# A change to a kernel

A Trainium2 kernel in raw Bass. Each change is traced through the code before it is run; then its result is given, and at the end why.

## The inputs

From the reference program:

~~~python
D_MODEL = 1024
BATCH = 1
SEQ = 256
DEPTH = 2
N_A = DEPTH // 2
N_B = DEPTH - N_A
D_FF = 2816
D_RNN = 1280
N_GATE_BLOCKS = 5
GATE_BW = D_RNN // N_GATE_BLOCKS
CONV_WIDTH = 4
LRU_C = 8.0
N_HEADS = 16
HEAD_DIM = D_MODEL // N_HEADS
DILATION_PAIRS = ((128, 1), (512, 4), (2048, 16))
N_GROUPS = len(DILATION_PAIRS)
DEEPNORM_ALPHA = float((2 * DEPTH) ** 0.25)
DEEPNORM_BETA = float((8 * DEPTH) ** -0.25)
LN_EPS = 1e-5
NEG_INF = -1e30
N_META = 16
CHUNK = 128
PAD = (-N_META) % CHUNK
RET_HEADS = 4
RET_DK = 48
RET_DV = 96
RET_QK = RET_HEADS * RET_DK
RET_W = RET_HEADS * RET_DV
POOL_WINDOWS = (2, 4, 8, 16)
POOL_GROUP = 64
POOL_W = len(POOL_WINDOWS) * POOL_GROUP
FOX_HEADS = 6
FOX_DH = 64
FOX_W = FOX_HEADS * FOX_DH
D_MIX = RET_W + POOL_W + FOX_W
IN_SPLITS = (RET_QK, RET_QK, RET_W, RET_W, POOL_W, FOX_W, FOX_W, FOX_W, FOX_HEADS)
D_IN = sum(IN_SPLITS)
D_FF_2 = -(-8 * D_MODEL // (3 * 256)) * 256
ROPE_BASE = 10000.0
NEG_INF_2 = -1e30
def setup_inputs(seed=0):
    out = dict(first_inputs(seed))
    for name, value in second_inputs(seed + 1).items():
        if name != "x":
            out[name + "_2"] = value
    return out
def setup_inputs(seed=0):
    import zlib
    import numpy as np
    out = dict(_drawn_inputs(seed))
    spreads = {}
    factors = {'rg_conv_b': 5.294,
     'rg_gate_b': 8.0,
     'ln_emb_g_2': 5.212,
     'ln_emb_b_2': 5.05,
     'ret_gn_g_2': 8.0,
     'ln1_g_2': 3.87,
     'ln1_b_2': 3.765,
     'ln2_g_2': 4.111,
     'ln2_b_2': 3.903}
    for name, (base, spread) in spreads.items():
        noise = np.random.default_rng([zlib.crc32(name.encode()), seed]).standard_normal(out[name].shape)
        drawn = base * np.exp(spread * noise) if base else spread * noise
        out[name] = __import__('jax').numpy.asarray(drawn.astype(out[name].dtype))
    for name, factor in factors.items():
        out[name] = (out[name] * factor).astype(out[name].dtype)
    return out
~~~

## The kernel

This version passes the check below. Parts that the changes do not touch are left out, as marked.

~~~python
import numpy as np
import concourse.bass as bass
from concourse import mybir
P = 128
D = 1024
KD = D // P
SEQ = 256
META = 16
TOK = SEQ + META
FF = 2816
KF = FF // P
HALF_F = KF // 2
# ... lines 13 to 29 left out
TOKEN_TILES = (slice(0, P), slice(P, SCORES))
# ... lines 31 to 110 left out
def build(nc, x_in, meta_in, par_in, con_in, bias_in, con2_in, poolw_in, weights, out):
# ... lines 112 to 121 left out
    def place(name, free, dtype=fp32):
        t = nc.alloc_sbuf_tensor_at(name, [P, *free], dtype, offset=cursor[0])
        cursor[0] += -(-4 * int(np.prod(free)) // 32) * 32
# ... lines 125 to 141 left out
    ident, ones_d, of_head = con[:, 0:P], con[:, P:2 * P], con[:, 2 * P:3 * P]
# ... lines 143 to 145 left out
    sums = place("sums", [2, TOK])
# ... lines 147 to 153 left out
    prod = place("prod", [2, TOK])
# ... lines 155 to 218 left out
    rot = place("rot", [4, TOK])
    assert cursor[0] <= hlo_at + KF * TOK * 4
    cursor[0] = rot_at
    sqh = place("sqh", [RET_TILES, TOK])
    cursor[0] = rot_in_at
    vr_tok = place("vr_tok", [3, RET_HEADS * RET_DV])
    assert cursor[0] <= rot_at
    psum = nc.psum_tensor("psum", [P, 8, 512], fp32)
    ps = psum.__enter__()
    sems = []
    def sem(name):
        s = nc.semaphore(name)
        sems.append(s)
        return s.__enter__()
    x_landed = [sem(f"x_landed{i}") for i in range(2)]
    par_landed = sem("par_landed")
    inputs_in = sem("inputs_in")
    zeros = sem("zeros")
    bias_landed = sem("bias_landed")
    con2_landed = sem("con2_landed")
    raw_landed = [sem(f"raw_landed{i}") for i in range(SLOTS)]
    w_hi_done = sem("w_hi_done")
    w_lo_done = sem("w_lo_done")
    chunk_used = sem("chunk_used")
    acc_free = sem("acc_free")
    x_hi_done = sem("x_hi_done")
    x_ready = sem("x_ready")
    ax_done = sem("ax_done")
    gate_done = sem("gate_done")
    small_out = sem("small_out")
    gate_whole = sem("gate_whole")
    up_whole = sem("up_whole")
    prod_done = sem("prod_done")
    half_added = sem("half_added")
    h_hi_done = sem("h_hi_done")
    h_ready = sem("h_ready")
    mean_done = sem("mean_done")
    shift_done = sem("shift_done")
# ... lines 257 to 262 stand in the diff
    value_means = sem("value_means")
    stat_done = sem("stat_done")
    msq_done = sem("msq_done")
    sq_done = sem("sq_done")
    var_ready = sem("var_ready")
    std_done = sem("std_done")
    rstd_done = sem("rstd_done")
    spread = sem("spread")
    xn_done = sem("xn_done")
    y_done = sem("y_done")
    out_landed = sem("out_landed")
    dve_step = sem("dve_step")
    act_step = sem("act_step")
    ser_e = sem("ser_e")
    spc_done = sem("spc_done")
    u_raw = sem("u_raw")
    pad_zero = sem("pad_zero")
    conv_done = sem("conv_done")
    u_hi_done = sem("u_hi_done")
    u_ready = sem("u_ready")
    tanh_done = sem("tanh_done")
    iu_done = sem("iu_done")
    dec_done = sem("dec_done")
    a2_done = sem("a2_done")
    v_arg = sem("v_arg")
    v_root = sem("v_root")
    gelu_done = sem("gelu_done")
    rg_prod = sem("rg_prod")
    rg_hi = sem("rg_hi")
    rg_ready = sem("rg_ready")
    vT_done = sem("vT_done")
    v_copied = sem("v_copied")
    round_scored = sem("round_scored")
    round_biased = sem("round_biased")
    scored = sem("scored")
    biased = sem("biased")
    nmax_done = sem("nmax_done")
    probs = sem("probs")
# ... lines 301 to 344 left out
            full = start
        for s in range(SLOTS * full, count):
            body(s // SLOTS, s % SLOTS)
    def at(st, i, j):
        return SLOTS * i + (st.n0 + j), (st.n0 + j) % SLOTS, i + (st.n0 + j) // SLOTS
    def ahead(st, i, j):
        cols = st.cols
        if isinstance(i, int) and SLOTS * i + j + AHEAD >= st.chunks:
            if st.next is None:
                return None
            cols = st.next.cols
        return *at(st, i, j + AHEAD), cols
    def early_split(st, i, j):
        return (st.name == "o" or st.name.startswith("mixo")) and isinstance(i, int) and SLOTS * i + j < 2
    norms = [("out0", SEQ, "x"), ("rg_out", SEQ, "x"), ("out1", SEQ, "x"), ("out2", SEQ, "x"),
             ("o", SEQ, "x"), ("out3", SEQ, "y"), ("emb", TOK, "x"), ("mixo0", TOK, "x"),
             ("out4", TOK, "x"), ("mixo1", SEQ, "x"), ("out5", SEQ, "y")]
    norm_no = {name: n for n, (name, _, _) in enumerate(norms)}
    version, versions = {"start": 0}, 1
    for name, _, kind in norms:
        if kind == "x":
            version[name] = versions
            versions += 1
    tok0 = lambda T: TOK - T
    x_of = {}
    now = "start"
    for st in stages:
        x_of[st.name] = version[now]
        if st.name in norm_no:
            now = st.name if st.name in version else "emb"
    tokens = {st.name: SEQ if st.n0 < by_name["mix0"].n0 or st.n0 > by_name["mix1"].n0 else TOK for st in stages}
    h_at = lambda st: META if st.name == "mixo1" else 0
    token_starts = lambda T: [tok0(T) + min(t * P, T - P) for t in range(-(-T // P))]
    two_banks = lambda s: s % 2
    round_bank = lambda n, e: 2 + 2 * (n % 2) + e
    mix_evicted = lambda st, kind, n: st.u0 + MIX_SLOT[kind, n] + 1
    decayed = lambda h: s_fox[:, h, 0:KEYS_ALL] if h < 2 else pT_fox[:, h - 2, :]
# ... lines 382 to 387 stand in the diff
    acc = lambda bank, T: ps[:, bank, 0:T]
    two_parts = lambda st: st.name[:-1] in ("in", "out") and tokens[st.name] == SEQ
    part = lambda bank, n: ps[:, bank, SEQ * n:SEQ * (n + 1)]
    halves_added = {f: sum(KD - 1 for g in range(f) if tokens[f"out{g}"] == SEQ) for f in range(6)}
    pairs_apart = {f: sum(KF for g in range(f) if tokens[f"in{g}"] == SEQ) for f in range(6)}
    h_base = [KF * f for f in range(6)]
    @block.sync
    def _(sp):
        def load(st, i, j, first=False):
            n, slot, _ = at(st, i, j)
            if not first:
                sp.wait_ge(w_lo_done, n - SLOTS + 1)
            sp.dma_start(raw[slot][:, 0:st.cols], weights[st.name][SLOTS * i + j]).then_inc(raw_landed[slot], 16)
        for st in stages:
            start = 0
            if st.n0 == 0:
                for j in range(SLOTS):
                    load(st, 0, j, first=True)
                    if j < 2:
                        half = slice(KD // 2 * j, KD // 2 * (j + 1))
                        sp.dma_start(r[:, half, META:TOK], x_in[:, half, :]).then_inc(x_landed[j], 16)
                    if j == 1:
                        sp.dma_start(par[:, :], par_in).then_inc(par_landed, 16)
                sp.dma_start(con[:, :], con_in).then_inc(inputs_in, 16)
                sp.dma_start(r[:, :, 0:META], meta_in).then_inc(inputs_in, 16)
                start = 1
            if st.name == "in1":
                sp.wait_ge(rg_ready, len(H_PARTS))
                sp.dma_start(dist[:, :, :], bias_in).then_inc(bias_landed, 16)
            if st.name == "in3":
                sp.wait_ge(at_ready, PAIRS)
                for j in range(SLOTS):
                    load(st, 0, j)
                    part = slice(N_B * j // SLOTS, N_B * (j + 1) // SLOTS)
                    sp.dma_start(con2[:, part], con2_in[:, part]).then_inc(con2_landed, 16)
                sp.dma_start(poolw[:, :, :, ], poolw_in).then_inc(con2_landed, 16)
                start = 1
            full = st.chunks // SLOTS
# ... lines 426 to 438 left out
    def _(pe):
        def products(slot, tile, hi, lo, bank, T, start, stop, rows=P):
            w = slice(tile * P, (tile + 1) * P)
            nc.tensor.matmul(acc(bank, T), whi[slot][0:rows, w], hi, start=start, stop=False)
            nc.tensor.matmul(acc(bank, T), whi[slot][0:rows, w], lo, start=False, stop=False)
            return nc.tensor.matmul(acc(bank, T), wlo[slot][0:rows, w], hi, start=False, stop=stop)
        def wide_products(slot, tile, split, bank, start, stop):
            w = slice(tile * P, (tile + 1) * P)
            nc.tensor.matmul(ps[:, bank, :], whi[slot][:, w], split, start=start, stop=False)
            return nc.tensor.matmul(part(bank, 0), wlo[slot][:, w], split[:, 0], start=False, stop=stop)
        def x_tile(k, T):
            return x_hi[:, k, tok0(T):TOK], x_lo[:, k, tok0(T):TOK]
        def x_products(st, slot, k, bank):
            T = tokens[st.name]
            if two_parts(st):
                return wide_products(slot, k, x_split[:, :, k, tok0(T):TOK], bank, k == 0, k == KD - 1)
# ... lines 455 to 494 left out
        def h_products(st, i, j, k, start, stop):
            T = tokens[st.name]
            t = slice(h_at(st), h_at(st) + T)
# ... lines 498 to 503 left out
        def keep_warm(count):
            for _ in range(count):
                nc.tensor.matmul(acc(7, SEQ), h_hi[:, 0, 0:P], h_hi[:, 0, 0:SEQ], start=True, stop=True)
        def shift(st, i, j):
            if isinstance(i, int) and i == 0 and j == (2 if st.chunks == 2 * KD else 1):
                T = tokens[st.name]
                pe.wait_ge(inputs_in, 32)
                pe.wait_ge(acc_free, st.u0 + 1)
                nc.tensor.matmul(acc(7, T), ones_d, r[:, 0, tok0(T):TOK], start=True, stop=True).then_inc(shift_done, 1)
        def ffn(f):
# ... lines 514 to 516 left out
            T = tokens[so.name]
# ... lines 518 to 524 left out
                    if t == 0 or k >= KF - 2:
                        pe.wait_ge(h_ready, h_base[f] + (HALF_F if k == 0 else KF - 2 if t == 0 else k + 1))
                    if two_parts(so) and not (isinstance(i, int) and 4 * i + j >= so.chunks - 2):
                        last = wide_products(slot, t, h_split[:, :, k, 0:T], j // 2, k == 0, k == KF - 1)
                    else:
                        last = products(slot, t, h_hi[:, k, 0:T], h_lo[:, k, 0:T], j // 2, T, k == 0, k == KF - 1)
                last.then_inc(chunk_used, 1)
                shift(so, i, j)
            steps(pe, so.chunks, half, start=1)
        def layer_norm(name):
            n = norm_no[name]
            T = norms[n][1]
            t = slice(tok0(T), TOK)
            starts = token_starts(T)
            def means(tile, first=False, last=False):
                return nc.tensor.matmul(acc(mean_bank(name), T), ones_d, tile[:, t], start=first, stop=last)
            def token_means(tile, bank, first=True, last=True):
                for m, c in enumerate(starts):
                    ins = nc.tensor.matmul(ps[:, bank, m:m + 1], tile[:, c:c + P], ones_d[:, 0:1],
                                           start=first and m == 0, stop=last and m == len(starts) - 1, skip_group_check=True)
                return ins
            if name == "emb":
                for k in range(KD):
                    pe.wait_ge(y_done, k + 1)
                    ins = means(r[:, k, :], k == 0, k == KD - 1)
                ins.then_inc(mean_done, 1)
                for k in range(EMB_SQUARES):
                    pe.wait_ge(sq_done, KD * n + k + 1)
                    token_means(sq[:, k, :], 5, k == 0, False)
                pe.wait_ge(emb_squares, 1)
                ins = token_means(sums[:, 1, :], 5, False)
            else:
                ns = norm_stages.index(name)
                pe.wait_ge(ax_shifted, (KD - 1) * (ns + 1))
                keep_warm(7)
                pe.wait_ge(values_summed, ns + 1)
                means(sums[:, 0, :], True, True).then_inc(mean_done, 1)
                token_means(sums[:, 0, :], 2).then_inc(value_means, 1)
                pe.wait_ge(squares_summed, ns + 1)
                ins = token_means(sums[:, 1, :], 5)
            ins.then_inc(stat_done, 1)
            keep_warm(6)
            pe.wait_ge(rstd_done, n + 1)
            for m, c in enumerate(starts):
                ins = nc.tensor.matmul(ps[:, 6, c - starts[0]:c - starts[0] + P], rstd_t[:, m:m + 1].broadcast_to([P, P]),
# ... lines 570 to 575 stand in the diff
            first_chunks(st)
            dense = [s for s, (kind, _) in enumerate(RG_ORDER) if kind != "gate"]
            for s in range(FIRST, st.chunks):
                kind, b = RG_ORDER[s]
                i, j = s // SLOTS, s % SLOTS
                if kind != "gate":
                    c = dense.index(s)
                    from_x(st, i, j, c % 4, st.u0 + (dense[c - 4] + 1 if c >= 4 else 0))
                    continue
                n, slot, _ = at(st, i, j)
                pe.wait_ge(w_lo_done, n + 1)
                if b:
                    pe.wait_ge(acc_free, st.u0 + RG_ORDER.index(("gate", b - 1)) + 1)
                pe.wait_ge(u_ready, 2 * b + 2)
                for m in range(4):
                    for k in range(2):
                        c = KR + 2 * b + k
                        last = products(slot, 2 * m + k, h_hi[:, c, 0:SEQ], h_lo[:, c, 0:SEQ], 4 + m, SEQ, k == 0, k == 1)
                last.then_inc(chunk_used, 1)
            early = range(H_PARTS[0][0], H_PARTS[1][1])
            for n in range(2):
                pe.wait_ge(rg_ready, n + 1)
                for j in range(2):
                    for k in range(*H_PARTS[n]):
                        begin(so, j, k)
            def ready(k):
                for n, (first, _) in enumerate(H_PARTS):
                    if k == first:
                        pe.wait_ge(rg_ready, n + 1)
            steps(pe, so.chunks, lambda i, j: from_h(so, i, j, KR, ready=ready, begun=(early, early, (), ())))
        def keys_values():
            st = by_name["kv"]
            all_from_x(st, lambda i, j: SLOTS * i + (st.u0 + j - 3))
            pe.wait_ge(acc_free, st.u0 + st.units)
            for t in range(2):
                for m in range(KD):
                    last = nc.tensor.transpose(ps[:, 4 + 2 * t + m // 4, (m % 4) * P:(m % 4 + 1) * P],
                                               sq[:, m, t * P:(t + 1) * P], ident)
            last.then_inc(vT_done, 1)
        def attention():
# ... lines 616 to 623 left out
            def scores(n):
# ... lines 625 to 628 left out
                for queries, keys in ((slice(0, P), slice(0, P)), (slice(P, SEQ), slice(0, SEQ))):
                    for e in range(2):
                        rows = slice(HD * e, HD * (e + 1))
# ... lines 632 to 686 left out
        def hybrid(l):
# ... lines 688 to 696 left out
            def token_tiles(t):
                return slice(QT_AT[t], QT_AT[t] + QT[t])
            def fox_scores(pair):
# ... lines 700 to 714 left out
                for q in range(3):
                    for h in heads:
                        rows = slice(HD * (h % 2), HD * (h % 2 + 1))
                        nc.tensor.matmul(out(h, q), qf[rows, pair, token_tiles(q)], kf[rows, pair, 0:FOX_COLS[q]],
                                         start=q != 1, stop=False, skip_group_check=True)
                for q in range(3):
                    for h in heads:
                        rows = slice(HD * (h % 2), HD * (h % 2 + 1))
# ... lines 723 to 758 left out
            def ret_scores():
                pe.wait_ge(rot_done, 4 * (l + 1))
                for k in range(3):
                    for half in range(2):
                        for h in range(RET_HEADS):
                            rows = slice(32 * h, 32 * h + 32)
# ... lines 765 to 782 left out
            def ret_variance():
                pe.wait_ge(ret_sq, RET_TILES * (l + 1))
                for n, (t, h) in enumerate(RET_SHARES):
                    c = RET_HEADS * t + h
                    ins = nc.tensor.matmul(ps[32 * h:32 * h + 32, 5, 0:TOK], of_head[:, c:c + 1].broadcast_to([P, 32]), sqh[:, t, :],
                                           start=n < RET_HEADS, stop=h in (0, 3) or n >= RET_HEADS, skip_group_check=True)
                ins.then_inc(ret_var, 1)
            def ret_spread(t):
# ... lines 791 to 793 left out
                nc.tensor.matmul(acc(5, TOK), con2[:, B_EXP + P * t:B_EXP + P * (t + 1)], std4[:, :],
                                 start=True, stop=True).then_inc(ret_bc, 1)
            def pool_products():
                pe.wait_ge(pool_done, l + 1)
                pe.wait_ge(biased, f0 + FOX_HEADS)
                for m in range(2):
                    last = nc.tensor.matmul(acc(2 + m, TOK), poolw[:, l, m, :], w_b[:, m, POOL_PAD:], start=True, stop=True)
# ... lines 801 to 849 left out
                    pe.wait_ge(at_ready, PAIRS + 3 * l + k - (RET_TILES + 2) + 1)
            for n, k in enumerate(BEGIN_ORDER):
                if n == 2:
                    fox_values(2)
                ready(k)
                for j in range(2):
                    begin(so, j, k, BEGIN_ORDER[0])
            early = BEGIN_ORDER
            steps(pe, so.chunks, lambda i, j: from_h(so, i, j, MIX_K, ready=ready, begun=(early, early, (), ())))
        pe.wait_ge(zeros, 1)
        for _ in range(8):
            nc.tensor.matmul(acc(7, SEQ), sums[:, 0, 0:P], sums[:, 0, 0:SEQ], start=True, stop=True)
        ffn(0)
        layer_norm("out0")
        recurrent()
        layer_norm("rg_out")
        ffn(1)
        layer_norm("out1")
        keys_values()
        ffn(2)
        layer_norm("out2")
        attention()
        layer_norm("o")
        ffn(3)
        layer_norm("out3")
        layer_norm("emb")
        for l in range(LAYERS_2):
            hybrid(l)
            layer_norm(f"mixo{l}")
            ffn(4 + l)
            layer_norm(f"out{4 + l}")
    @block.gpsimd
    def _(pool):
        for name in norm_stages:
            if by_name[name].next:
                n, slot, _, cols = ahead(by_name[name].next, 0, 0)
                pool.wait_ge(w_lo_done, n)
# ... lines 887 to 892 stand in the diff
        def link(ins):
            own[0] += 1
            ins.then_inc(act_step, 1)
            act.wait_ge(act_step, own[0])
        def round_chunk(n, slot, rnd, cols, count=1):
            act.wait_ge(raw_landed[slot], 16 * rnd + 16)
            if not isinstance(n, int) or n >= SLOTS:
                act.wait_ge(chunk_used, n - SLOTS + 1)
            nc.scalar.activation(whi[slot][:, 0:cols], raw[slot][:, 0:cols], ACT.Copy).then_inc(w_hi_done, count)
        def next_chunk(st, i, j, count=1):
            a = ahead(st, i, j)
            if a:
                round_chunk(*a, count)
        def round_ahead(st, i, j, count=1):
            if early_split(st, i, j):
                return
            if st.name in behind_norm and isinstance(i, int) and i == 0:
                if j < 2:
                    next_chunk(st, i, j + 2)
                if not st.name.startswith("mix"):
                    residual((0, 0, 2, 5)[j], (0, 2, 5, KD)[j])
            else:
                next_chunk(st, i, j, count)
        last_norm = []
        def residual(first, end):
            n, t = last_norm
            for k in range(first, end):
                nc.scalar.activation(ax[:, k, t], r[:, k, t], ACT.Identity, scale=ALPHA,
                                     bias=ab[:, KD * n + k:KD * n + k + 1]).then_inc(ax_done, 1)
        def root_table():
            nc.scalar.activation(spare[:, :], eps[:, :], ACT.Sqrt)
        def before_norm(st):
            if st.next:
                round_chunk(*ahead(st.next, 0, 0))
        def start():
            round_chunk(0, 0, 0, stages[0].cols)
            for k in range(KD):
                act.wait_ge(x_landed[k // (KD // 2)], 16)
                nc.scalar.activation(x_hi[:, k, META:TOK], r[:, k, META:TOK], ACT.Copy).then_inc(x_hi_done, 1)
# ... lines 932 to 934 left out
            nc.scalar.activation(ab[:, :], par[:, C_B:C_B + N_LN * KD], ACT.Copy, scale=ALPHA)
            link(nc.scalar.activation(lser[:, 0, :], par[:, C_LAM:C_LAM + KR], ACT.Abs))
            nc.scalar.activation(lser[:, 1, :], lser[:, 0, :], ACT.Exp, scale=-1.0).then_inc(ser_e, 1)
        def first_ax(half):
            for k in range(KD // 2 * half, KD // 2 * (half + 1)):
                nc.scalar.activation(ax[:, k, META:TOK], r[:, k, META:TOK], ACT.Copy, scale=ALPHA).then_inc(ax_done, 1)
        def ffn(f):
            st = by_name[f"in{f}"]
            T = tokens[st.name]
            def round_product(i, b):
                act.wait_ge(prod_done, 2 * i + (pairs_apart[f] + b + 1))
                nc.scalar.activation(h_hi[:, 2 * i + b, 0:T], prod[:, b % 2, 0:T], ACT.Copy).then_inc(h_hi_done, 1)
            def step(i, j):
# ... lines 948 to 950 left out
                if two_parts(st):
# ... lines 952 to 955 left out
                    nc.scalar.activation(small[:, b, j % 2, :], part(j, 1), ACT.Copy).then_inc(small_out, 1)
# ... lines 957 to 959 left out
                elif j % 2 == 0:
                    act.wait_ge(chunk_used, SLOTS * i + (st.n0 + j + 1))
                    act.wait_ge(acc_free, 2 * i + (st.u0 + j // 2 - 1))
                    nc.scalar.activation(sgate[:, j // 2, 0:T], acc(j, T), ACT.Silu).then_inc(gate_done, 1)
            steps(act, st.chunks, step, start=1)
            if two_parts(st):
                round_product(st.chunks // SLOTS, -1)
            so = by_name[f"out{f}"]
            def out_step(i, j):
                round_ahead(so, i, j)
                if isinstance(i, int) and SLOTS * i + j == so.chunks - SLOTS:
                    root_table()
                if j % 2:
                    if isinstance(i, int) and SLOTS * i + j == so.chunks - 1:
                        before_norm(so)
                    square(so, 2 * i, j // 2)
            steps(act, so.chunks, out_step, start=1)
        def square(st, i, j):
            T = tokens[st.name]
            t = slice(tok0(T), TOK)
            if isinstance(i, int) and i + j == 0:
                return
            if isinstance(i, int) and i + j == 1:
                act.wait_ge(shifted, norm_stages.index(st.name) + 1)
                nc.scalar.activation(sq[:, 0, t], r[:, 0, t], ACT.Square).then_inc(sq_done, 1)
            act.wait_ge(acc_free, i + (st.u0 + j + 1))
            nc.scalar.activation(sq[:, i + j, t], r[:, i + j, t], ACT.Square).then_inc(sq_done, 1)
        def squares(st):
            def step(i, j):
                m = SLOTS * i + j
                round_ahead(st, i, j)
                if m == SLOTS:
                    root_table()
                if m:
                    square(st, 0, m - 1)
                if m == st.chunks - 1:
                    before_norm(st)
            steps(act, st.chunks, step)
            square(st, 0, st.chunks - 1)
        def layer_norm(name):
            n = norm_no[name]
            _, T, kind = norms[n]
            t = slice(tok0(T), TOK)
# ... lines 1003 to 1009 stand in the diff
                nc.scalar.activation(std_t[:, 0:nt], ps[:, 5, 0:nt], ACT.Sqrt, bias=eps[:, 0:1]).then_inc(std_done, 1)
            else:
                ns = norm_stages.index(name)
                act.wait_ge(value_means, ns + 1)
# ... lines 1014 to 1019 stand in the diff
            b = lambda k: par[:, C_B + KD * n + k:C_B + KD * n + k + 1]
            for k in range(KD):
                act.wait_ge(xn_done, KD * n + k + 1)
                if kind == "x":
                    nc.scalar.activation(x_hi[:, k, t], r[:, k, t], ACT.Identity, bias=b(k)).then_inc(x_hi_done, 1)
                else:
                    nc.scalar.activation(r[:, k, t], r[:, k, t], ACT.Identity, bias=b(k)).then_inc(y_done, 1)
            last_norm[:] = n, t
        def recurrent():
            st = by_name["rg"]
            col = lambda c, k: par[:, c + k:c + k + 1]
            def round_u(m):
                act.wait_ge(conv_done, m + 1)
                nc.scalar.activation(h_hi[:, KR + m, 0:SEQ], uc[:, m, :], ACT.Copy).then_inc(u_hi_done, 1)
            def tanh(m):
                nc.scalar.activation(tnh[:, m, :], dec[:, m, :], ACT.Tanh, scale=spc[:, m:m + 1]).then_inc(tanh_done, 1)
            def decay(m):
                act.wait_ge(tanh_done, m + 1)
                nc.scalar.activation(dec[:, m, :], dec[:, m, :], ACT.Exp, scale=nspc[:, m:m + 1]).then_inc(dec_done, 1)
            def decay_squared(half):
                act.wait_ge(dec_done, 5 * half + 5)
                if half:
                    act.wait_ge(v_arg, 1)
                nc.scalar.activation(a2[:, :, :], dec[:, 5 * half:5 * half + 5, :], ACT.Square).then_inc(a2_done, 1)
            def root(half):
                c = slice(5 * half, 5 * half + 5)
                act.wait_ge(v_arg, half + 1)
                nc.scalar.activation(tnh[:, c, :], tnh[:, c, :], ACT.Sqrt).then_inc(v_root, 1)
            def gelu(part):
                first, end = H_PARTS[part]
                act.wait_ge(acc_free, st.u0 + RG_ORDER.index(("y", end - 1)) + 1)
                nc.scalar.activation(ybr[:, first:end, :], ybr[:, first:end, :], ACT.Gelu_apprx_tanh).then_inc(gelu_done, 1)
            def round_result(part):
                first, end = H_PARTS[part]
                act.wait_ge(rg_prod, part + 1)
                nc.scalar.activation(h_hi[:, first:end, 0:SEQ], dec[:, first:end, :], ACT.Copy).then_inc(rg_hi, 1)
            act.wait_ge(pad_zero, 1)
            for s, (kind, m) in enumerate(RG_ORDER):
# ... lines 1058 to 1081 left out
                if kind == "u":
                    bank = acc((m % 4), SEQ)
                    if m >= 2:
                        act.wait_ge(conv_done, m - 1)
                    nc.scalar.activation(upad[:, m % 2, CONV - 1:], bank, ACT.Copy).then_inc(u_raw, 1)
                    nc.scalar.activation(uc[:, m, :], bank, ACT.Identity, scale=col(C_CW, (CONV - 1) * KR + m),
                                         bias=col(C_CB, m)).then_inc(acc_free, 1)
                elif kind == "gate":
                    for d in range(2):
                        nc.scalar.activation(dec[:, 2 * m + d, :], acc(4 + d, SEQ), ACT.Sigmoid, bias=col(C_GB, 2 * m + d))
                    for d in range(2):
                        last = nc.scalar.activation(ybr[:, 2 * m + d, :], acc(6 + d, SEQ), ACT.Sigmoid,
                                                    bias=col(C_GB, KR + 2 * m + d))
                    last.then_inc(acc_free, 1)
                else:
                    act.wait_ge(iu_done, m // 2 + 1)
                    nc.scalar.activation(ybr[:, m, :], acc((KR + m) % 4, SEQ), ACT.Copy).then_inc(acc_free, 1)
# ... lines 1099 to 1102 left out
        def keys_values():
            st = by_name["kv"]
            for s in range(2 * KD):
# ... lines 1106 to 1108 left out
                nc.scalar.activation(dst, acc(s % SLOTS, SEQ), ACT.Copy).then_inc(acc_free, 1)
            act.wait_ge(vT_done, 1)
            for t in range(2):
                for half in range(2):
                    nc.scalar.activation(v_tok[:, t, 512 * half:512 * half + 512], ps[:, 4 + 2 * t + half, :],
                                         ACT.Copy).then_inc(v_copied, 1)
        def attention():
            st = by_name["q"]
            def query_tile(s):
# ... lines 1118 to 1121 left out
                nc.scalar.activation(qT[:, hp % 2, g, :], acc(two_banks(s), SEQ), ACT.Copy,
# ... lines 1123 to 1132 left out
            def copy_transposed(a):
# ... lines 1134 to 1137 left out
                nc.scalar.activation(pT[:, e, :], ps[:, 6, 0:SCORES], ACT.Copy).then_inc(pT_copied, 1)
            def round_output(hp):
                act.wait_ge(pv_done, 2 * hp + 2)
                nc.scalar.activation(h_hi[:, hp, 0:SEQ], acc(7, SEQ), ACT.Copy).then_inc(at_hi, 1)
# ... lines 1142 to 1159 left out
        def hybrid(l):
# ... lines 1161 to 1163 left out
            def tile(s):
                src = acc(mix_bank(s), TOK)
# ... lines 1166 to 1184 left out
                nc.scalar.activation(dst, src, ACT.Copy, scale=scale).then_inc(acc_free, 1)
# ... lines 1186 to 1200 left out
            def copy_transposed(h):
# ... lines 1202 to 1204 left out
                for k in range(3):
                    c = slice(KEY_AT[k], KEY_AT[k] + KEY_COLS[k])
                    last = nc.scalar.activation(pT_fox[0:QT[k], h % 2, c], ps[0:QT[k], 4, c], ACT.Copy)
                last.then_inc(pT_copied, 1)
            def round_output(hp):
                act.wait_ge(pv_done, HEADS + f0 + 2 * hp + 2)
                nc.scalar.activation(h_hi[:, RET_TILES + 2 + hp, :], acc(5, TOK), ACT.Copy).then_inc(at_hi, 1)
            def copy_values():
                cols = FOX_W
                act.wait_ge(vt2_done, 2 * l + 2)
                for t in range(3):
                    last = nc.scalar.activation(vf_tok[0:QT[t], t, 0:cols], ps[0:QT[t], 2 + t, 0:cols], ACT.Copy)
                last.then_inc(vt2_copied, 1)
            def copy_output(t):
                act.wait_ge(ret_o, RET_TILES * l + t + 1)
                nc.scalar.activation(osb[:, t, :], acc(RET_BANK[t], TOK), ACT.Copy).then_inc(ret_osb, 1)
                nc.scalar.activation(sqh[:, t, :], acc(RET_BANK[t], TOK), ACT.Square).then_inc(ret_sq, 1)
            for s in range(WIN_TILES):
# ... lines 1223 to 1227 left out
                if s == 3:
                    nc.scalar.activation(sel_r[:, :], con2[:, B_SEL:B_SEL + FOX_HEADS * P], ACT.Copy).then_inc(sel_done, 1)
# ... lines 1230 to 1234 left out
                if s == 12:
                    act.wait_ge(ret_var, l + 1)
                    nc.scalar.activation(std4[:, :], acc(5, TOK), ACT.Sqrt, bias=eps[:, 0:1]).then_inc(ret_std, 1)
# ... lines 1238 to 1265 left out
            for m in range(2):
                nc.scalar.activation(h_hi[:, RET_TILES + m, :], acc(2 + m, TOK), ACT.Copy,
# ... lines 1268 to 1286 left out
        layer_norm("emb")
# ... lines 1288 to 1293 left out
    def _(dve):
# ... lines 1295 to 1301 left out
        def rest_of_chunk(n, slot, rnd, cols):
            dve.wait_ge(w_hi_done, n + 1)
            V.tensor_tensor(wlo[slot][:, 0:cols], raw[slot][:, 0:cols], f(whi[slot][:, 0:cols]),
                            ALU.subtract).then_inc(w_lo_done, 1)
# ... lines 1306 to 1326 left out
        def start():
            V.memset(sums[:, :, :], 0.0).then_inc(zeros, 1)
# ... lines 1329 to 1331 left out
            for k in range(KD):
                dve.wait_ge(x_hi_done, k + 1)
                V.tensor_tensor(x_lo[:, k, META:TOK], r[:, k, META:TOK], f(x_hi[:, k, META:TOK]),
                                ALU.subtract).then_inc(x_ready, 1)
# ... lines 1336 to 1348 left out
        def ffn(fn):
            st = by_name[f"in{fn}"]
            T = tokens[st.name]
            h0 = h_base[fn]
            def rest_of_product(i, b):
                dve.wait_ge(h_hi_done, 2 * i + (h0 + b + 1))
                V.tensor_tensor(h_lo[:, 2 * i + b, 0:T], prod[:, b % 2, 0:T], f(h_hi[:, 2 * i + b, 0:T]),
                                ALU.subtract).then_inc(h_ready, 1)
            def step(i, j):
# ... lines 1358 to 1360 left out
                if two_parts(st):
# ... lines 1362 to 1372 left out
                    V.tensor_tensor(prod[:, b, 0:T], sgate[:, b, 0:T], whole[:, b, 1, :], ALU.mult).then_inc(prod_done, 1)
                elif j % 2:
# ... lines 1375 to 1378 left out
                    V.tensor_tensor(prod[:, b, 0:T], sgate[:, b, 0:T], acc(j, T), ALU.mult).then_inc(acc_free, 1)
                    dve.wait_ge(acc_free, 2 * i + (st.u0 + b + 1))
                    V.tensor_copy(h_hi[:, p, 0:T], prod[:, b, 0:T]).then_inc(h_hi_done, 1)
                    dve.wait_ge(h_hi_done, 2 * i + (h0 + b + 1))
                    V.tensor_tensor(h_lo[:, p, 0:T], prod[:, b, 0:T], f(h_hi[:, p, 0:T]),
                                    ALU.subtract).then_inc(h_ready, 1)
# ... lines 1385 to 1393 left out
        def add_tile(st, i, j, bank, chunks_used, scale):
            T = tokens[st.name]
            t = slice(tok0(T), TOK)
# ... lines 1397 to 1399 left out
            def less_shift(tile, signal):
                return V.scalar_tensor_tensor(tile, acc(7, T), float(-KD), tile, ALU.mult, ALU.add).then_inc(signal, 1)
            if first:
                dve.wait_ge(ax_done, KD * (x_of[st.name] + 1))
            if isinstance(i, int) and m == 1:
                dve.wait_ge(shift_done, norm_stages.index(st.name) + 1)
                less_shift(r[:, 0, t], shifted)
            if not first:
                less_shift(ax[:, m, t], ax_shifted)
                dve.wait_ge(ax_shifted, i + ((KD - 1) * norm_stages.index(st.name) + j))
            if not first and not (isinstance(i, int) and m == 1):
                dve.wait_ge(sq_done, i + (KD * norm_no[st.name] + j))
                V.tensor_tensor(sums[:, :, t], sums[:, :, t], r_sq[:, :, i + (j - 1), t], ALU.add)
# ... lines 1413 to 1417 left out
            V.scalar_tensor_tensor(r[:, m, t], acc(bank, T), scale, ax[:, m, t], ALU.mult, ALU.add).then_inc(acc_free, 1)
            if isinstance(i, int) and m == 1:
                dve.wait_ge(sq_done, KD * norm_no[st.name] + 1)
                V.tensor_copy(sums[:, :, t], r_sq[:, :, 0, t])
            if last:
                dve.wait_ge(acc_free, st.u0 + st.units)
                V.tensor_tensor(sums[:, 0, t], sums[:, 0, t], r[:, m, t], ALU.add).then_inc(values_summed, 1)
                dve.wait_ge(sq_done, KD * (norm_no[st.name] + 1))
                V.tensor_tensor(sums[:, 1, t], sums[:, 1, t], sq[:, m, t], ALU.add).then_inc(squares_summed, 1)
        def add_to_ax(st):
            def step(i, j):
                rest_ahead(st, i, j)
                add_tile(st, SLOTS * i, j, j, SLOTS * i + (st.n0 + j + 1), 1.0)
            steps(dve, st.chunks, step)
        def layer_norm(name):
            n = norm_no[name]
            _, T, kind = norms[n]
            t = slice(tok0(T), TOK)
            nt = len(token_starts(T))
            def centre(k):
                mean = acc(mean_bank(name), T).unsqueeze(1).broadcast_to([P, 2, T])
                V.tensor_tensor(r[:, k:k + 2, t], r[:, k:k + 2, t], mean, ALU.subtract).then_inc(xc_done, 1)
            dve.wait_ge(mean_done, n + 1)
            if name == "emb":
                for k in range(0, KD, 2):
                    centre(k)
                for k in range(EMB_SQUARES + 1, KD):
                    dve.wait_ge(sq_done, KD * n + k + 1)
                    part = sq[:, EMB_SQUARES, :] if k == EMB_SQUARES + 1 else sums[:, 1, :]
                    link(V.tensor_tensor(sums[:, 1, :], part, sq[:, k, :], ALU.add))
                dve.sem_inc(emb_squares, 1)
            else:
                centre(0)
                ns = norm_stages.index(name)
                dve.wait_ge(msq_done, ns + 1)
                dve.wait_ge(stat_done, n + 1)
                V.tensor_tensor(var_t[:, 0:nt], ps[:, 5, 0:nt], msq[:, 0:nt], ALU.subtract).then_inc(var_ready, 1)
            dve.wait_ge(std_done, n + 1)
# ... lines 1456 to 1470 stand in the diff
                if k and kind == "x":
                    c = C_B + KD * n + k - 1
                    dve.wait_ge(x_hi_done, KD * v + k)
                    V.scalar_tensor_tensor(x_lo[:, k - 1, t], r[:, k - 1, t], par[:, c:c + 1], f(x_hi[:, k - 1, t]),
                                           ALU.add, ALU.subtract).then_inc(x_ready, 1)
            if name != "out3":
                nxt = by_name["out3" if name == "emb" else name].next
                if nxt:
                    dve.wait_ge(w_lo_done, nxt.n0 + 3)
                    rest_of_chunk(*ahead(nxt, 0, 1))
        def recurrent():
            st = by_name["rg"]
            V.memset(upad[:, :, 0:CONV - 1], 0.0).then_inc(pad_zero, 1)
            def rest_of_u(m):
                dve.wait_ge(u_hi_done, m + 1)
                V.tensor_tensor(h_lo[:, KR + m, 0:SEQ], uc[:, m, :], f(h_hi[:, KR + m, 0:SEQ]), ALU.subtract).then_inc(u_ready, 1)
            def convolve(m):
                dve.wait_ge(u_raw, m + 1)
                dve.wait_ge(acc_free, st.u0 + RG_ORDER.index(("u", m)) + 1)
                for j in range(CONV - 1):
                    ins = V.scalar_tensor_tensor(uc[:, m, :], upad[:, m % 2, j:j + SEQ],
                                                 par[:, C_CW + j * KR + m:C_CW + j * KR + m + 1], uc[:, m, :], ALU.mult, ALU.add)
                    if j < CONV - 2:
                        link(ins)
                ins.then_inc(conv_done, 1)
            def gate_input(b):
                dve.wait_ge(acc_free, st.u0 + RG_ORDER.index(("gate", b)) + 1)
                c = slice(2 * b, 2 * b + 2)
                V.tensor_tensor(uc[:, c, :], uc[:, c, :], ybr[:, c, :], ALU.mult).then_inc(iu_done, 1)
            def root_argument(half):
                c = slice(5 * half, 5 * half + 5)
                dve.wait_ge(a2_done, half + 1)
                V.scalar_tensor_tensor(tnh[:, c, :], a2[:, :, :], 1.0, tnh[:, c, :], ALU.add, ALU.mult).then_inc(v_arg, 1)
            def scaled_input(part):
                c = slice(*H_PARTS[part])
                dve.wait_ge(v_root, min(part, 1) + 1)
                V.tensor_tensor(uc[:, c, :], uc[:, c, :], tnh[:, c, :], ALU.mult).then_inc(dve_step, 1)
# ... lines 1508 to 1515 left out
            def product(part):
                c = slice(*H_PARTS[part])
# ... lines 1518 to 1520 left out
            def rest_of_result(part):
                first, end = H_PARTS[part]
                dve.wait_ge(rg_hi, part + 1)
                V.tensor_tensor(h_lo[:, first:end, 0:SEQ], dec[:, first:end, :], f(h_hi[:, first:end, 0:SEQ]),
                                ALU.subtract).then_inc(rg_ready, 1)
            for s, (kind, m) in enumerate(RG_ORDER):
                if (kind, m) in RG_VECTOR:
# ... lines 1528 to 1531 left out
                    V.tensor_tensor(wlo[slot][:, 0:cols], raw[slot][:, 0:cols], f(whi[slot][:, 0:cols]),
                                    ALU.subtract).then_inc(w_lo_done, 1)
# ... lines 1534 to 1564 left out
        def attention():
# ... lines 1566 to 1593 left out
            def rest_of_output(hp):
                dve.wait_ge(at_hi, hp + 1)
                V.tensor_tensor(h_lo[:, hp, 0:SEQ], acc(7, SEQ), f(h_hi[:, hp, 0:SEQ]), ALU.subtract).then_inc(at_ready, 1)
# ... lines 1597 to 1611 left out
        def hybrid(l):
# ... lines 1613 to 1618 left out
            def cumulative_logits(part):
                e, s, s2, p = sgate[lr, 1, :], prod[lr, 0, :], prod[lr, 1, :], frow[lr, 0, :]
# ... lines 1621 to 1660 left out
            def rest_of_output(hp):
                dve.wait_ge(at_hi, PAIRS + 3 * l + hp + 1)
                k = RET_TILES + 2 + hp
                V.tensor_tensor(h_lo[:, k, :], acc(5, TOK), f(h_hi[:, k, :]), ALU.subtract).then_inc(at_ready, 1)
            def rotate(which):
# ... lines 1666 to 1668 left out
                for half, (p, q, op) in enumerate(((cos, sin, ALU.subtract), (sin, cos, ALU.add))):
# ... lines 1670 to 1674 left out
            def pool(part):
                dve.wait_ge(acc_free, mix_evicted(st, "pool", 1))
                end = POOL_PAD + TOK
                both = slice(0, 2)
                tok = slice(POOL_PAD, end)
                if part == 1:
                    cnt = con2[:, B_CNT:B_CNT + 2 * TOK].rearrange("p (m t) -> p m t", m=2)
                    link(V.tensor_tensor(w_b[:, :, tok], w_b[:, :, tok], cnt, ALU.mult))
                    V.tensor_tensor(w_b[:, :, tok], w_b[:, :, tok], up[:, :, tok], ALU.subtract).then_inc(pool_done, 1)
# ... lines 1684 to 1693 left out
            def decay(h):
# ... lines 1695 to 1697 left out
                for k in range(3):
                    at = slice(KEY_AT[k], KEY_AT[k] + KEY_COLS[k])
# ... lines 1700 to 1702 left out
            def centre_values():
# ... lines 1704 to 1708 left out
                for t in range(3):
                    n = QT[t]
                    less = v_sum[0:n, t, :].unsqueeze(2).broadcast_to([n, RET_HEADS, RET_DV])
# ... lines 1712 to 1714 left out
            def norm_output(t):
                n = RET_TILES * l + t
                dve.wait_ge(ret_bc, n + 1)
                V.scalar_tensor_tensor(osb[:, t, :], osb[:, t, :], par[:, C_GN + n:C_GN + n + 1], acc(5, TOK),
                                       ALU.mult, ALU.mult).then_inc(ret_norm, 1)
            def gated(t):
# ... lines 1721 to 1726 left out
                V.tensor_tensor(h_lo[:, t, :], osb[:, t, :], f(h_hi[:, t, :]), ALU.subtract).then_inc(ret_ready, 1)
            def rest_of_pool(m):
                dve.wait_ge(pool_hi, 2 * l + m + 1)
                V.scalar_tensor_tensor(h_lo[:, RET_TILES + m, :], acc(2 + m, TOK),
                                       par[:, C_PS + 2 * l + m:C_PS + 2 * l + m + 1], f(h_hi[:, RET_TILES + m, :]),
                                       ALU.mult, ALU.subtract).then_inc(pool_ready, 1)
# ... lines 1733 to 1813 left out
        layer_norm("emb")
# ... lines 1815 to 1824 left out
def constants():
# ... lines 1826 to 1867 left out
    for n, w in enumerate(POOL_WINDOWS):
        rows = slice(64 * (n % 2), 64 * (n % 2) + 64)
# ... lines 1870 to 1894 left out
def kernel(**inputs):
# ... lines 1896 to 1936 left out
    for l in range(LAYERS_2):
        for n in range(len(POOL_WINDOWS)):
            s = slice(64 * (n % 2), 64 * (n % 2) + 64)
# ... lines 1940 to 1954 left out
~~~

## The check

Each version is built for the chip and then run in the instruction-level simulator with its race detector on. The run must end, and the outputs must be finite and agree with the reference within bounds. A version can fail by a data race, a semaphore race, a deadlock, NaN or inf, wrong values, a read of memory that it has not written, or a refusal by the build. The simulator fills memory that was never written with NaN and refuses most reads of bytes that still belong to an earlier tile.

## Change 1, to the kernel above

~~~diff
--- before.py
+++ after.py
@@ -257,6 +257,9 @@
     shifted = sem("shifted")
     ax_shifted = sem("ax_shifted")
     xc_done = sem("xc_done")
+    mean_again = sem("mean_again")
+    mean_copied = sem("mean_copied")
+    pool_centred = sem("pool_centred")
     emb_squares = sem("emb_squares")
     values_summed = sem("values_summed")
     squares_summed = sem("squares_summed")
@@ -382,6 +385,7 @@
     out_bank = (4, 5, 6, 7)
     mix_bank = lambda s: s if s < 4 else s % 2
     logits, carry = slice(0, HD), slice(HD, 2 * HD)
+    xc_before = lambda n: 2 * n + (2 if n > norm_no["emb"] else 0)
     mean_bank = lambda name: 3 if name == "emb" else 4
     norm_stages = [x[0] for x in norms if x[0] != "emb"]
     behind_norm = {a.next.name for a in stages if a.name in norm_no and a.next}
@@ -570,6 +574,8 @@
                                        ident, start=True, stop=True)
             ins.then_inc(spread, 1)
             keep_warm(12)
+            if name != "emb":
+                pe.wait_ge(mean_copied, norm_stages.index(name) + 1)
         def recurrent():
             st, so = by_name["rg"], by_name["rg_out"]
             pe.wait_ge(acc_free, st.u0)
@@ -887,6 +893,12 @@
                 pool.wait_ge(w_hi_done, n + 1)
                 nc.gpsimd.tensor_tensor(wlo[slot][:, 0:cols], raw[slot][:, 0:cols], whi[slot][:, 0:cols].bitcast(fp32),
                                         ALU.subtract).then_inc(w_lo_done, 1)
+            T = tokens[name]
+            t = slice(tok0(T), TOK)
+            pool.wait_ge(mean_copied, norm_stages.index(name) + 1)
+            for k in (4, 6):
+                mean = prod[:, 0, t].unsqueeze(1).broadcast_to([P, 2, T])
+                nc.gpsimd.tensor_tensor(r[:, k:k + 2, t], r[:, k:k + 2, t], mean, ALU.subtract).then_inc(pool_centred, 1)
     @block.scalar
     def _(act):
         own = [0]
@@ -1003,7 +1015,7 @@
             nt = len(token_starts(T))
             if name == "emb":
                 for k in range(KD):
-                    act.wait_ge(xc_done, 4 * n + k // 2 + 1)
+                    act.wait_ge(xc_done, xc_before(n) + k // 2 + 1)
                     nc.scalar.activation(sq[:, k, :], r[:, k, :], ACT.Square).then_inc(sq_done, 1)
             if name == "emb":
                 act.wait_ge(stat_done, n + 1)
@@ -1014,6 +1026,8 @@
                 nc.scalar.activation(msq[:, 0:nt], ps[:, 2, 0:nt], ACT.Square).then_inc(msq_done, 1)
                 act.wait_ge(var_ready, ns + 1)
                 nc.scalar.activation(std_t[:, 0:nt], var_t[:, 0:nt], ACT.Sqrt, bias=eps[:, 0:1]).then_inc(std_done, 1)
+                act.wait_ge(mean_again, ns + 1)
+                nc.scalar.activation(prod[:, 0, t], acc(3, T), ACT.Copy).then_inc(mean_copied, 1)
             nxt = None if name == "out3" else by_name["out3" if name == "emb" else name].next
             if nxt:
                 round_chunk(*ahead(nxt, 0, 1))
@@ -1456,15 +1470,12 @@
             V.reciprocal(rstd_t[:, 0:nt], std_t[:, 0:nt]).then_inc(rstd_done, 1)
             if name != "emb":
                 centre(2)
-                centre(4)
             dve.wait_ge(spread, n + 1)
-            dve.wait_ge(xc_done, 4 * n + 3)
+            dve.wait_ge(xc_done, xc_before(n + 1))
             v = version.get(name, 0)
             for k in range(KD + 1):
-                if k == 2 and name != "emb":
-                    centre(6)
-                if k == 6:
-                    dve.wait_ge(xc_done, 4 * n + 4)
+                if k in (4, 6) and name != "emb":
+                    dve.wait_ge(pool_centred, 2 * norm_stages.index(name) + k // 2 - 1)
                 if k < KD:
                     V.scalar_tensor_tensor(r[:, k, t], r[:, k, t], par[:, C_G + KD * n + k:C_G + KD * n + k + 1],
                                            acc(6, T), ALU.mult, ALU.mult).then_inc(xn_done, 1)
~~~

### Trace

1. The diff, hunk by hunk.
- Hunk 1 declares three semaphores: `mean_again`, `mean_copied`, `pool_centred`.
- Hunk 2 adds `xc_before = lambda n: 2 * n + (2 if n > norm_no["emb"] else 0)`.
- Hunk 3 adds to the PE `layer_norm`, after `keep_warm(12)`, a wait `mean_copied >= ns + 1` for every norm but "emb".
- Hunk 4 adds to GpSimd, per norm stage, a wait on `mean_copied` and two subtractions on `r[:, 4:6, t]` and `r[:, 6:8, t]` of `prod[:, 0, t]` broadcast, each incrementing `pool_centred`.
- Hunk 5 changes the ACT wait on `xc_done` in "emb" to `xc_before(n) + k // 2 + 1`.
- Hunk 6 adds to ACT a wait `mean_again >= ns + 1`, then a copy of PSUM bank 3 (`acc(3, T)`) into `prod[:, 0, t]`, incrementing `mean_copied`.
- Hunk 7 removes `centre(4)` and `centre(6)` from DVE, changes the wait to `xc_before(n + 1)`, drops the wait `xc_done >= 4 * n + 4`, and adds waits on `pool_centred` at k = 4 and 6.

2. The count of `xc_done`. `norm_no` gives out0 = 0, rg_out = 1, out1 = 2, out2 = 3, o = 4, out3 = 5, emb = 6, mixo0 = 7, out4 = 8, mixo1 = 9, out5 = 10. An ordinary norm now calls `centre(0)` and `centre(2)`, two increments; "emb" calls `centre` for k = 0, 2, 4, 6, four increments. The totals after each norm are 2, 4, 6, 8, 10, 12, 16, 18, 20, 22, 24. The DVE wait `xc_before(n + 1)` gives 2 for n = 0, 12 for n = 5 (6 > 6 is false), 16 for n = 6, 18 for n = 7 and 24 for n = 10. All match. The ACT waits in "emb" are 12 + 1 to 12 + 4, that is 13 to 16, one per `centre`. The arithmetic holds.

3. The count of `pool_centred`. `norm_stages` has ten names, ns = 0 to 9, and the new GpSimd lines sit at loop level, outside `if by_name[name].next`. Each trip adds two. DVE waits for `2 * ns + k // 2 - 1`: for ns = 0 this is 1 at k = 4 and 2 at k = 6; for ns = 5 it is 11 and 12; for ns = 9 it is 19 and 20. These replace the removed wait on `4 * n + 4` and cover tiles 4 to 7, provided GpSimd reaches its subtractions.

4. Legality and shapes. GpSimd reads `r` and `prod`, both SBUF, so the rule in the Trainium skill, "PSUM — Partial Sum Buffer", that GpSimd has no PSUM access is respected. `prod` is `[2, TOK]`, 272 columns; `t` is 16:272 for T = 256 and 0:272 for T = 272, within bounds. The broadcast `[P, 2, T]` matches `r[:, k:k + 2, t]`. `acc(3, T)` is `ps[:, 3, 0:T]`, at most 272 of 512 columns. No memory is added. `tokens[name]` against `norms[n][1]`: "mixo1" depends on `n0` values in lines left out, so that match cannot be formed here.

5. Who increments `mean_again`? The name occurs twice in the diff: `mean_again = sem("mean_again")` and `act.wait_ge(mean_again, ns + 1)`. The semaphore is new, so no unchanged line, printed or left out, can refer to it; any increment has to stand in the diff. The increments the diff adds are `.then_inc(pool_centred, 1)` and `.then_inc(mean_copied, 1)`, and no other. The PE norm branch remains `means(sums[:, 0, :], True, True).then_inc(mean_done, 1)`, `token_means(sums[:, 0, :], 2).then_inc(value_means, 1)` and `ins.then_inc(stat_done, 1)`. Nothing raises `mean_again`, so on the first norm, out0 with ns = 0, the wait for 1 is never met.

6. Who writes bank 3 with the mean? `mean_bank` returns 3 only for "emb" and 4 otherwise, and the diff adds no matmul into `acc(3, T)`. For the ten ordinary norms the copy would read whatever an earlier stage left in bank 3, which is not the mean. That would be a wrong-value fault, but the copy stands behind the wait of step 5 and never issues.

7. The run up to the stall, for out0 (n = 0, ns = 0).
- PE raises `mean_done`, `value_means` and `stat_done` to 1.
- DVE runs `centre(0)` (`xc_done` = 1); ACT squares bank 2 (`msq_done` = 1); DVE forms `var_t` (`var_ready` = 1); ACT takes the root (`std_done` = 1) and then stops at `mean_again >= 1`.
- DVE runs the reciprocal (`rstd_done` = 1) and `centre(2)` (`xc_done` = 2). PE writes bank 6, raises `spread`, runs `keep_warm(12)` and stops at `mean_copied >= 1`.
- GpSimd does its weight subtraction if `w_lo_done >= n` and `w_hi_done >= n + 1` are met; the ACT `before_norm(so)` precedes the norm. It then stops at `mean_copied >= 1`.
- DVE scales k = 0 (`xn_done` = 1) and k = 1, then needs `x_hi_done >= KD * v + k` = 8 + 1 = 9. That increment comes from the ACT loop `act.wait_ge(xn_done, KD * n + k + 1)`, which lies after the blocked wait. `x_hi_done` stays at 8 from `start()`, so DVE stops.
- SP's `load` waits on `w_lo_done`, which DVE and GpSimd no longer raise, and stops a few chunks later.
Every engine ends on a wait that traces back to `mean_again`. The Trainium skill, "Debugging Trainium Hangs", names an unsatisfiable set of semaphore waits as a usual cause of a hang.

8. Can a race come before the stall? The instructions that execute before it are those of the passing version, less `centre(4)`. DVE's scaling of `r[:, 0, t]` and `r[:, 1, t]` follows `xc_done >= 2`, which covers both `centre(0)` and `centre(2)`, and `spread >= 1`, which covers bank 6. The changed ACT wait belongs to "emb", six norms later. The new writes to `prod` and `r` are never reached. No new unordered access precedes the stall.

9. The remaining places. The write of `prod[:, 0, t]` against earlier `round_product` and `rest_of_product` reads would need ordering through the waits ahead of the copy that raises `mean_copied`, and GpSimd's write of `r[:, 4:8, t]` against the ACT squares and the DVE sums would need it through `mean_copied`; that chain passes `var_ready`, which follows `stat_done` and `squares_summed`. Whether it would close is moot, as these instructions do not run. The full count of semaphores lies partly in lines left out; three more is small growth against the 256 per core.

10. Weighing. The wait on `mean_again` is unmet on every schedule and is met first, in the norm out0; the stale read of bank 3 ranks below it because it sits behind that wait. The declaration and the wait without the matching matmul and increment look like an unfinished edit of a real optimisation, not a timing stub. The forecast is a deadlock with ACT stuck at `mean_again >= 1` and the other engines waiting on it.

Verdict before the run: it deadlocks (chance of passing: 1 in 100).

### Result

The version deadlocked.

~~~text
DeadlockException: Deadlock detected!
simulate(): machine quiescent with 20 timeline(s) still parked — deadlock:
  core 0 I-10146: parked on SemWait { wait: SyncWait { sync_type: semaphore, id: 131, ant_name: Some("mean_again"), wait_mode: sem_ge_imm, wait_value: Some(1), wait_reg: None }, receive_overhead_ns: 8 }
  core 0 I-13118: parked on SemWait { wait: SyncWait { sync_type: semaphore, id: 115, ant_name: Some("x_hi_done"), wait_mode: sem_ge_imm, wait_value: Some(9), wait_reg: None }, receive_overhead_ns: 7 }
[cut]
~~~

## Trying a fix

Step 5 found it: ACT is parked on `mean_again` (id 131) at 1, and DVE on `x_hi_done` at 9, as step 7 says; the message is cut thereafter. The repair must supply step 6's missing mean in bank 3, with the increment, once per ordinary norm.

~~~diff
--- before.py
+++ after.py
@@ -565,4 +565,5 @@
                 means(sums[:, 0, :], True, True).then_inc(mean_done, 1)
                 token_means(sums[:, 0, :], 2).then_inc(value_means, 1)
+                nc.tensor.matmul(acc(3, T), ones_d, sums[:, 0, t], start=True, stop=True).then_inc(mean_again, 1)
                 pe.wait_ge(squares_summed, ns + 1)
                 ins = token_means(sums[:, 1, :], 5)
~~~

Each ordinary norm now raises `mean_again` once, after `values_summed`, so the sums are complete and the stage's printed reads of bank 3 are over. The wait on `mean_copied` keeps the next stage off the bank, and `pool_centred` orders later writes of `prod`, `r` and `sums`. The counts of steps 2 and 3 remain unchanged. The remaining risk is a use of bank 3 or `prod` in left-out lines; a pass is likely. Chance of passing: 90 in 100.

The patched version passed the check.

The run confirms that the matmul cures the fault: the waits are met and the values hold, in the simulator only, as the patched version was not run on a chip. It gives up no part of the change and adds no wait; the matmul only stands ahead of the sums behind `stat_done` in TensorE's queue. Behind `ins.then_inc(stat_done, 1)`, for every norm but "emb", it should serve too. The pass bears out the forecast on the left-out lines.

## Why change 1 failed

The rule comes from the code: a `wait_ge` passes only once its count is reached, and a semaphore that no line increments stays at 0. Before the change VectorE subtracted the mean from all tiles itself, straight from PSUM, so its wait on `mean_done` was enough and no second mean had to be awaited. A chip would hang too (not run): the Trainium skill, "Debugging Trainium Hangs", lists unsatisfiable semaphore waits as a cause.

The trace in hindsight. Step 5 decided it. Step 7 derived the second parked wait exactly; its stops for TensorE, GpSimd and SP are not in the printed part of the message.

The patched version, which leaves the lines of steps 4 and 9 alone, met no fault in the build or the simulator over what was left open: step 4's match of `tokens[name]` for "mixo1" (left-out lines), step 9's ordering of `prod[:, 0, t]` and `r[:, 4:8, t]`, and the semaphore total, which is a matter of the build. It agrees with the counts of steps 2 and 3. Step 6's stale bank 3 was never reached in the failing run; the added matmul fills that bank.

To carry over. When a change adds a semaphore or a wait, or moves or drops an increment, list every use of the name and match each `wait_ge` to increments that bring the count to its value and do not themselves stand behind that wait. Check likewise that a newly read PSUM bank has a writer of the intended data.
